# A change to a kernel

A Trainium2 kernel in raw Bass. Each change is traced through the code before it is run; then its result is given, and at the end why.

## The inputs

From the reference program:

~~~python
D_MODEL = 2048
BATCH = 1
SEQ = 512
DEPTH = 1
CHUNK = 64
W_A = D_MODEL // 2
W_B = D_MODEL // 2
D_MIX = W_A + W_B
H_A = 8
D_K = W_A // H_A
D_V = W_A // H_A
CONV_WIDTH = 31
N_IN = 4 * W_A + 3 * W_B
EPS = 1e-6
LB_FLOOR = 1e-30
kernel_name = "hgrn2_conformer_hybrid_trunk"
_drawn_inputs = setup_inputs
def setup_inputs(seed: int = 0) -> dict:
    key = jax.random.key(seed)
    ks = jax.random.split(key, 12)
    f32 = jnp.float32
    x = jax.random.normal(ks[0], (BATCH, SEQ, D_MODEL), f32)
    pre_norm_g = 1.0 + 0.05 * jax.random.normal(ks[1], (DEPTH, D_MODEL), f32)
    post_norm_g = 1.0 + 0.05 * jax.random.normal(ks[2], (DEPTH, D_MODEL), f32)
    w_in = jax.random.normal(ks[3], (DEPTH, D_MODEL, N_IN), f32) * D_MODEL ** -0.5
    lb_logits = 0.5 * jax.random.normal(ks[4], (DEPTH, W_A), f32)
    hg_norm_g = 1.0 + 0.05 * jax.random.normal(ks[5], (DEPTH, D_V), f32)
    dw_kernel = jax.random.normal(ks[6], (DEPTH, CONV_WIDTH, W_B), f32) * CONV_WIDTH ** -0.5
    dw_bias = 0.02 * jax.random.normal(ks[7], (DEPTH, W_B), f32)
    conv_ln_g = 1.0 + 0.05 * jax.random.normal(ks[8], (DEPTH, W_B), f32)
    conv_ln_b = 0.02 * jax.random.normal(ks[9], (DEPTH, W_B), f32)
    w_out = jax.random.normal(ks[10], (DEPTH, D_MIX, D_MODEL), f32) * D_MIX ** -0.5
    return {"x": x, "pre_norm_g": pre_norm_g, "post_norm_g": post_norm_g, "w_in": w_in,
            "lb_logits": lb_logits, "hg_norm_g": hg_norm_g, "dw_kernel": dw_kernel,
            "dw_bias": dw_bias, "conv_ln_g": conv_ln_g, "conv_ln_b": conv_ln_b, "w_out": w_out}
def setup_inputs(seed=0):
    import zlib
    import numpy as np
    out = dict(_drawn_inputs(seed))
    spreads = {}
    factors = {'dw_bias': 3.836, 'conv_ln_g': 2.777, 'conv_ln_b': 7.651}
    for name, (base, spread) in spreads.items():
        noise = np.random.default_rng([zlib.crc32(name.encode()), seed]).standard_normal(out[name].shape)
        drawn = base * np.exp(spread * noise) if base else spread * noise
        out[name] = __import__('jax').numpy.asarray(drawn.astype(out[name].dtype))
    for name, factor in factors.items():
        out[name] = (out[name] * factor).astype(out[name].dtype)
    return out
~~~

## The kernel

This version passes the check below. Parts that the changes do not touch are left out, as marked.

~~~python
from contextlib import ExitStack
import concourse.bass as bass
from concourse import mybir
def build_layer(nc, x, pre_norm_g, post_norm_g, w_in, lb_logits, hg_norm_g, dw_kernel, dw_bias,
                conv_ln_g, conv_ln_b, w_out, out):
    fp32, fp32r, i8 = mybir.dt.float32, mybir.dt.float32r, mybir.dt.int8
    ALU, ACT, AX = mybir.AluOpType, mybir.ActivationFunctionType, mybir.AxisListType
    ds = bass.ds
    P = 128
    _, T, D = x.shape
    W_A = lb_logits.shape[1]
    W_B = dw_bias.shape[1]
    TAPS = dw_kernel.shape[1]
    H = W_A // P
    J = W_B // P
    KT = D // P
    HK = KT // 2
    TT = T // P
    UW = HK * P
    RING = 4
# ... lines 21 to 24 left out
    AHEAD = 2
    CONV_T, HEAD_T = 3, 4
    CONV_U, HEAD_U = 2 * CONV_T, 2 * HEAD_T
    N_HEAD = J * CONV_U
    N_OUT = N_HEAD + H * HEAD_U
    CHUNKS = D // 512
    OUT_U = (W_A + W_B) // (2 * P)
    N_END = N_OUT + CHUNKS * OUT_U
# ... lines 33 to 36 left out
    LEVELS = [64, 32, 16, 8, 4, 2]
    NL = len(LEVELS)
    COPIES = NL + 1
    WHOLE = 2
    HALF = T // 2
    PAIRS = [0, 1, 2] + [H // 2 + q for q in range(J // 2)] + [3]
    MIX_AT = [2 * q + r for q in PAIRS for r in range(2)]
    ctx = ExitStack()
    with ctx:
        def sb(name, shape, dt=fp32):
            return ctx.enter_context(nc.sbuf_tensor(name, shape, dt))
        def sems(names):
            return [ctx.enter_context(nc.semaphore(n)) for n in names.split()]
        h_hi = sb("h_hi", [P, KT * T], fp32r)
        h_lo = sb("h_lo", [P, KT * T], fp32r)
        w_raw = sb("w_raw", [P, RING * UW])
        w_hi = sb("w_hi", [P, RING * UW], fp32r)
        w_lo = sb("w_lo", [P, RING * UW], fp32r)
        mix = sb("mix", [P, KT * T])
        gates = sb("gates", [P, J * T])
        work = sb("work", [P, 21 * T])
        def part(n, k=1):
            return work[:, n * T:(n + k) * T]
        t1, t2, t3, t4 = (part(n) for n in range(4))
        bcum, key, qry, kmod = (part(n) for n in range(4, 8))
# ... lines 62 to 67 stand in the diff
        grow = work[0:KT, 0:P]
# ... lines 69 to 76 stand in the diff
        HGC = NPAR * J
        tap = sb("tap", [P, 2 * (TAPS + 1)])
        lnp = sb("lnp", [P, 2])
        lbw = sb("lbw", [P, 4 * H])
        lbp = sb("lbp", [P, 3 * H])
        hcur = sb("hcur", [P, 3])
        ebl = sb("ebl", [P, TT])
        ssq = sb("ssq", [P, TT * CHUNKS])
# ... lines 85 to 90 stand in the diff
        def x_banks(tt):
            return bank(0, 4) if tt == 1 else bank(4, 4)
        def x_half(tt, half):
            return mix[:, tt * D + half * UW:tt * D + (half + 1) * UW].rearrange("p (k t) -> p k t", t=P)
        def h_half(h, tt, half):
            return h[:, :].rearrange("p (k t) -> p k t", t=T)[:, half * HK:(half + 1) * HK, tt * P:(tt + 1) * P]
        LV0, LV1, XB, OB = bank(4), bank(5), bank(6), bank(7)
        (x_in0, x_in1, x_in2, x_in3, gain_in, par_in, res_in, stored) = sems(
            "x_in0 x_in1 x_in2 x_in3 gain_in par_in res_in stored")
        x_in = [x_in0, x_in1, x_in2, x_in3]
        raw_in = sems("raw_in0 raw_in1 raw_in2 raw_in3")
        (hi_done, lo_done, unit_done) = sems("hi_done lo_done unit_done")
        (pool_c, ident_ready, masks_ready, par_t, par_ready, lb_v, lb_s) = sems(
            "pool_c ident_ready masks_ready par_t par_ready lb_v lb_s")
        (gain_t, gain_col, eps_ready, x_ss, x_rst, x_scaled, x_tr, x_norm, x_hi, x_lo) = sems(
            "gain_t gain_col eps_ready x_ss x_rst x_scaled x_tr x_norm x_hi x_lo")
        (ug_s, ug_taken, glu_ready, u_taken, gb_taken, tap_ready, tap_done, ysum_done) = sems(
            "ug_s ug_taken glu_ready u_taken gb_taken tap_ready tap_done ysum_done")
        (mean_done, cen_done, csq_done, vacc_done, var_done, lnr_s) = sems(
            "mean_done cen_done csq_done vacc_done var_done lnr_s")
        (ln_x, ln_v, ln_s, ln_sig) = sems("ln_x ln_v ln_s ln_sig")
        (gate_taken, gate_s, gate_ls, gate_sig, gate_ready) = sems(
            "gate_taken gate_s gate_ls gate_sig gate_ready")
        (hc_ready, f_s, f_v, f_la, key_ready, q_taken, v_taken) = sems(
            "hc_ready f_s f_v f_la key_ready q_taken v_taken")
        (pair_d, pair_e, lev_d, lev_e, lev_ready, kdec_e, kdec_ready, qdec_e, qdec_ready, ebl_ready) = sems(
# ... lines 117 to 124 stand in the diff
        def cut(t, m, odd):
            return t.rearrange("p (g two m) -> p g two m", two=2, m=m)[:, :, odd, :]
        def pair_exp(first):
# ... lines 128 to 133 stand in the diff
        def run_pairs(m):
            return [(2 * m * r, m * r) for r in range(P // (2 * m))]
        def held(eng, value):
            return value if isinstance(value, int) else eng.to_reg(value)
        @block.sync
        def _(sp):
            def load_unit(n, slot, src, width):
                sp.dma_start(w_raw[:, slot * UW:(slot + 1) * UW].rearrange("p (k c) -> p k c", c=width),
                             src.rearrange("(k p) c -> p k c", p=P)).then_inc(raw_in[slot], 16)
            def in_unit(n, slot, half, col):
                load_unit(n, slot, w_in[0, half * UW:(half + 1) * UW, ds(col, P)], P)
            def conv_loads(i, first=False):
                for r in range(2):
                    for s in range(CONV_U):
# ... lines 148 to 152 left out
                        if first and m == RING:
                            par_loads()
                        if not (first and m < RING):
                            cut_before = held(sp, n - RING + 1)
                            sp.wait_ge(raw_in[m % RING], 16)
                            sp.wait_ge(lo_done, cut_before)
                        in_unit(n, m % RING, s % 2, CONV_COLS[s // 2] + (2 * i + r) * P)
# ... lines 160 to 175 left out
            with sp.Fori(0, H) as h:
                for u in range(HEAD_U):
                    n = N_HEAD + HEAD_U * h + u
                    cut_before = held(sp, n - RING + 1)
                    sp.wait_ge(raw_in[u % RING], 16)
                    sp.wait_ge(lo_done, cut_before)
                    in_unit(n, u % RING, u % 2, HEAD_COLS[u // 2] + h * P)
            with sp.Fori(0, CHUNKS) as c:
                for s in range(OUT_U):
                    n = N_OUT + OUT_U * c + s
                    cut_before = held(sp, n - RING + 1)
                    sp.wait_ge(raw_in[s % RING], 16)
                    sp.wait_ge(lo_done, cut_before)
                    load_unit(n, s % RING, w_out[0, 2 * P * PAIRS[s]:2 * P * (PAIRS[s] + 1), ds(c * 512, 512)], 512)
            parts = 0
            for tt in range(TT):
# ... lines 192 to 196 left out
        @block.gpsimd
        def _(pool):
            g = nc.gpsimd
            count = [0]
            def link(ins):
# ... lines 202 to 208 stand in the diff
            link(g.memset(mask[:], 1))
            def lo_unit(n, s):
                pool.wait_ge(hi_done, n + 1)
                a = slice(s * UW, (s + 1) * UW)
                g.tensor_tensor(w_lo[:, a], w_raw[:, a], w_hi[:, a].bitcast(fp32), ALU.subtract).then_inc(lo_done, 1)
# ... lines 214 to 225 stand in the diff
                                           channel_multiplier=1)
                return g.affine_select(out=w, in_=w, pattern=then, compare_op=ALU.is_ge, fill=0.0, base=base,
                                       channel_multiplier=-1)
            PEEL = 3
            for n in range(PEEL * RING):
                lo_unit(n, n % RING)
                if 4 <= n < 4 + NL - WHOLE + 1:
                    link(mask_step(n - 4, False))
                    link(mask_step(n - 4, True))
            g.memset(probs, 0.0).then_inc(masks_ready, 1)
            with pool.Fori(PEEL, N_END // RING) as i:
                for s in range(RING):
                    lo_unit(RING * i + s, s)
# ... lines 239 to 246 stand in the diff
                A(w_hi[:, a], w_raw[:, a], ACT.Copy).then_inc(hi_done, 1)
            def softplus_of_abs(src, tmp, sem, base):
                A(tmp, src, ACT.Abs).then_inc(sem, 1)
                act.wait_ge(sem, base + 1)
                A(tmp, tmp, ACT.Exp, scale=-1.0).then_inc(sem, 1)
                act.wait_ge(sem, base + 2)
# ... lines 253 to 262 left out
            def x_hi_part(tt, half):
                act.wait_ge(x_norm, 2 * tt + half + 1)
                A(h_half(h_hi, tt, half), x_half(tt, half), ACT.Copy).then_inc(x_hi, 1)
# ... lines 266 to 268 left out
            hi_unit(0, 0, 0, first=True)
            x_hi_part(0, 0)
            hi_unit(1, 1, 0, first=True)
# ... lines 272 to 275 left out
            hi_unit(2, 2, 0, first=True)
            x_stats(3)
            hi_unit(3, 3, 0, first=True)
# ... lines 279 to 282 left out
            A(lbw[:, 0:H], lbw[:, 0:H], ACT.Exp).then_inc(lb_s, 1)
            act.wait_ge(lb_v, 5)
            A(lbp[:, 0:H], lbw[:, H:2 * H], ACT.Ln, scale=-1.0, bias=1.0).then_inc(lb_s, 1)
            A(lbw[:, 3 * H:4 * H], lbw[:, 2 * H:3 * H], ACT.Ln).then_inc(lb_s, 1)
            def take_gb(j):
                act.wait_ge(unit_done, CONV_U * (j + 1))
                A(gates[:, ds(j * T, T)], bank(gb_bank[0]), ACT.Copy).then_inc(gb_taken, 1)
            def conv_channel(j, r, q0, first, start):
                for s in range(CONV_U):
                    m = CONV_U * r + s + AHEAD
                    if not (start and m < RING):
                        hi_unit(CONV_U * j + s + AHEAD, m % RING, q0 + m // RING)
# ... lines 295 to 311 left out
            def ln_square(j):
# ... lines 313 to 315 left out
                A((t1, t2)[j % 2], mix[:, (H + j) * T:(H + j + 1) * T], ACT.Square).then_inc(csq_done, 1)
# ... lines 317 to 321 left out
            def ln_tile(j, s):
                if s == 0:
                    act.wait_ge(ln_v, 7 * j + 2)
                    A(t3, t1, ACT.Abs).then_inc(ln_s, 1)
                    A(t4, gates[:, ds(j * T, T)], ACT.Abs).then_inc(ln_s, 1)
# ... lines 327 to 333 left out
            def own(h, u, first):
                base = N_HEAD + HEAD_U * h
                if u == 2:
                    act.wait_ge(unit_done, base + 2)
                    if not first:
                        act.wait_ge(head_done, h - 1) if not isinstance(h, int) or h > 1 else None
# ... lines 340 to 351 left out
                if u == 4:
                    act.wait_ge(unit_done, base + 4)
                    if not first:
                        act.wait_ge(lev_done, 4 * h - 3)
                    A(qry, bank(1), ACT.Copy, scale=Q_SCALE).then_inc(q_taken, 1)
# ... lines 357 to 359 left out
                if u == 5:
# ... lines 361 to 364 left out
                    A(cut(kmod, 1, 1), cut(kmod, 1, 1), ACT.Exp).then_inc(lev_e, 1)
                    A(cut(kmod, 1, 0), cut(key, 1, 0), ACT.Copy).then_inc(lev_e, 1)
                    if not first:
                        act.wait_ge(st_done, h)
                        act.wait_ge(st_v, 3 * h)
                    for c in range(TT - 1):
                        A(kdec[:, c * P:(c + 1) * P], bcum[:, c * P:(c + 1) * P], ACT.Exp, scale=-1.0,
                          bias=bcum[:, (c + 1) * P - 1:(c + 1) * P]).then_inc(kdec_e, 1)
                    A(ebl[:, 0:TT - 1], bcum.rearrange("p (c t) -> p c t", t=P)[:, 0:TT - 1, P - 1], ACT.Exp).then_inc(ebl_ready, 1)
                if u == 6:
                    if not first:
                        act.wait_ge(o_done, h)
                    A(qdec[:, P:T], bcum[:, P:T], ACT.Exp).then_inc(qdec_e, 1)
                    act.wait_ge(unit_done, base + 6)
                    A(vals, bank(0), ACT.Copy).then_inc(v_taken, 1)
                    act.wait_ge(pair_d, h + 1)
                    A(pair_exp(first), pair_exp(first), ACT.Exp).then_inc(pair_e, 1)
            def late(g, u, first):
                if u == 0:
                    act.wait_ge(unit_done, N_HEAD + HEAD_U * (g + 1))
                    if not first:
                        act.wait_ge(head_done, g)
                    A(sgate, bank(1), ACT.Copy).then_inc(gate_taken, 1)
                    act.wait_ge(gate_taken, g + 1)
                    softplus_of_abs(sgate, t4, gate_s, 3 * g)
                if u == 1:
                    act.wait_ge(vt_done, g + 1)
                    A(vals, XB, ACT.Copy).then_inc(vt_taken, 1)
                    act.wait_ge(gate_ls, g + 1)
                    A(t4, t4, ACT.Exp).then_inc(gate_sig, 1)
                if u == 2:
                    act.wait_ge(kt_done, g + 1)
                    A(kdec[:, 0:T - P], XB[:, 0:T - P], ACT.Copy).then_inc(kt_taken, 1)
                if u == 6:
                    act.wait_ge(o_done, g + 1)
# ... lines 400 to 413 stand in the diff
                    gb_bank[0] = 1
                    take_gb(J - 1)
                own(0, u, True)
                if u >= 6:
                    for j in range(J // 2 * (u - 6), J // 2 * (u - 5)):
# ... lines 419 to 425 stand in the diff
                    own(h, u, False)
                    if u in (4, 5):
                        ln_tile(h - 1, u - 4)
            head_rest(1, True)
            with act.Fori(2, H) as h:
                head_rest(h, False)
            def mix_hi(at):
                m = MIX_AT[at]
                act.wait_ge(unit_done, N_OUT - 1 if at < HK else N_OUT)
                if m < H:
                    act.wait_ge(head_done, m + 1)
                else:
# ... lines 438 to 451 stand in the diff
                out_hi(0, s)
                late(H - 1, s, False)
                if s in (2, 3):
                    ln_tile(J - 1, s - 2)
                for at in {0: (6, 7), 1: (8, 9), 2: (10, 11), 3: (12,), 5: (13, 14), 7: (15,)}.get(s, ()):
                    mix_hi(at)
                if s == 5:
                    act.dma_start(gates[:, 0:D], post_norm_g[0].partition_broadcast(P)).then_inc(gain_in, 16)
            for c in range(1, CHUNKS):
                for s in range(OUT_U):
                    out_hi(c, s)
                    if c == 1 and s == 0:
                        act.wait_ge(mlo_done, KT)
                        for tt in range(TT):
# ... lines 466 to 469 left out
            for tt in range(TT):
                take_sq(CHUNKS - 1, tt)
                act.wait_ge(y_ssum, tt + 1)
                A(rst[:, tt:tt + 1], rst[:, TT + tt:TT + tt + 1], ACT.Ln, scale=1.0 / D, bias=EPSB).then_inc(y_rs, 1)
# ... lines 474 to 476 left out
        def _(dve):
# ... lines 478 to 481 left out
            def x_scale(tt):
                dve.wait_ge(x_rst, tt + 1)
                for half in range(2):
                    a = mix[:, tt * D + half * UW:tt * D + (half + 1) * UW]
                    V.tensor_scalar(a, a, rst[:, tt:tt + 1], None, ALU.mult).then_inc(x_scaled, 1)
            def x_gain(tt, half):
                dve.wait_ge(x_tr, 2 * tt + half + 1)
                g = gcol[:, half * HK:(half + 1) * HK].rearrange("p (k one) -> p k one", one=1)
                V.tensor_tensor(x_half(tt, half),
                                x_banks(tt)[:, half * UW:(half + 1) * UW].rearrange("p (k t) -> p k t", t=P),
                                g.broadcast_to([P, HK, P]), ALU.mult).then_inc(x_norm, 1)
            def x_lo_part(tt, half):
                dve.wait_ge(x_hi, 2 * tt + half + 1)
                V.tensor_tensor(h_half(h_lo, tt, half), x_half(tt, half), h_half(h_hi, tt, half).bitcast(fp32),
                                ALU.subtract).then_inc(x_lo, 1)
            dve.wait_ge(gain_t, 1)
            V.tensor_copy(gcol, bank(0)[:, 0:KT]).then_inc(gain_col, 1)
            dve.wait_ge(gain_col, 1)
            x_scale(0)
            x_gain(0, 0)
            x_scale(1)
            x_gain(0, 1)
            x_gain(1, 0)
# ... lines 505 to 519 left out
            V.tensor_tensor(lbw[:, 0:H], lgt, lgt, ALU.subtract).then_inc(lb_v, 1)
            dve.wait_ge(lb_s, 1)
            V.reciprocal(lbw[:, H:2 * H], lbw[:, 0:H]).then_inc(lb_v, 1)
            dve.wait_ge(lb_v, 2)
            V.tensor_tensor(lbw[:, 0:H], lbw[:, 0:H], lbw[:, H:2 * H], ALU.mult).then_inc(lb_v, 1)
            dve.wait_ge(lb_v, 3)
            V.tensor_tensor(lbw[:, H:2 * H], lbw[:, 0:H], lbw[:, 0:H], ALU.subtract).then_inc(lb_v, 1)
            dve.wait_ge(lb_v, 4)
            V.tensor_scalar(lbw[:, 2 * H:3 * H], lbw[:, H:2 * H], LB_FLOOR, 2.0 ** 50, ALU.max, ALU.mult).then_inc(lb_v, 1)
            dve.wait_ge(lb_s, 3)
            V.tensor_scalar(lbp[:, H:2 * H], lbw[:, 3 * H:4 * H], LN2_50, None, ALU.subtract).then_inc(lb_v, 1)
            dve.wait_ge(lb_v, 6)
            V.tensor_tensor(lbp[:, 2 * H:3 * H], lbp[:, 0:H], lbp[:, H:2 * H], ALU.subtract).then_inc(lb_v, 1)
            def conv_taps(j, r, a, b):
                acc = bank(2 + r)
                tp = tap[:, r * (TAPS + 1):(r + 1) * (TAPS + 1)]
                for w in range(a, b):
                    src = apad[r][:, w:w + T]
                    if w == 0:
                        V.tensor_scalar(acc, src, tp[:, 0:1], tp[:, TAPS:TAPS + 1], ALU.mult, ALU.add).then_inc(tap_done, 1)
                    else:
                        dve.wait_ge(tap_done, TAPS * j + w)
                        dst = acc if w < TAPS - 1 else mix[:, ds((H + j) * T, T)]
                        V.scalar_tensor_tensor(dst, src, tp[:, w:w + 1], acc, ALU.mult, ALU.add).then_inc(tap_done, 1)
            def add_to_sum(j, first):
                dve.wait_ge(tap_done, TAPS * (j + 1))
                y = mix[:, ds((H + j) * T, T)]
# ... lines 547 to 556 left out
            def conv_channel(j, r, first, second):
                for s in range(CONV_U):
                    if s == 2:
                        dve.wait_ge(ug_s, 3 * (j + 1))
                        V.scalar_tensor_tensor(glu, bank((3 * r) % 2), 0.0, glu, ALU.min, ALU.subtract).then_inc(ug_taken, 1)
# ... lines 562 to 578 left out
            def centre():
                dve.wait_ge(mean_done, 1)
                for j in range(J):
                    y = mix[:, (H + j) * T:(H + j + 1) * T]
# ... lines 583 to 592 left out
            def ln_tile(j, s, first):
                y = mix[:, ds((H + j) * T, T)]
# ... lines 595 to 603 left out
                if s == 1:
                    dve.wait_ge(ln_s, 4 * (j + 1))
                    V.scalar_tensor_tensor(t3, t1, 0.0, t3, ALU.min, ALU.subtract).then_inc(ln_v, 1)
                    V.scalar_tensor_tensor(t4, gb, 0.0, t4, ALU.min, ALU.subtract).then_inc(ln_v, 1)
                    dve.wait_ge(ln_v, 7 * j + 4)
                    V.tensor_tensor(t3, t3, t4, ALU.add).then_inc(ln_v, 1)
# ... lines 610 to 614 left out
            def own(h, u, first):
                base = N_HEAD + HEAD_U * h
                if u == 2:
                    if not first:
                        dve.wait_ge(f_la, 3 * h)
                    V.tensor_copy(hcur[:, :], lbp[:, :].rearrange("p (n j) -> p n j", j=H)[:, :, h]).then_inc(hc_ready, 1)
                    dve.wait_ge(f_s, 3 * (h + 1))
                    V.scalar_tensor_tensor(t2, bank(0), 0.0, t1, ALU.min, ALU.subtract).then_inc(f_v, 1)
                    V.scalar_tensor_tensor(t3, bank(0), 0.0, t1, ALU.max, ALU.add).then_inc(f_v, 1)
                if u == 3:
# ... lines 625 to 633 left out
                    for c in range(TT):
                        v = slice(c * P, (c + 1) * P)
                        V.tensor_tensor_scan(bcum[:, v], ones[:, :], t2[:, v], 0.0, ALU.mult, ALU.add).then_inc(f_v, 1)
                    dve.wait_ge(f_v, 8 * h + 8)
                    level_diffs(0, 4)
                if u == 4:
                    level_diffs(4, 6)
                    V.tensor_tensor(cut(kmod, 1, 1), cut(bcum, 1, 0), cut(bcum, 1, 1), ALU.subtract).then_inc(lev_d, 1)
# ... lines 642 to 646 left out
                if u == 6:
# ... lines 648 to 650 left out
                    V.tensor_tensor(cut(kmod, 1, 1), cut(kmod, 1, 1), cut(key, 1, 1), ALU.mult)
# ... lines 652 to 655 left out
                    V.tensor_tensor(pair_exp(first), cut(bcum, 1, 1)[:, :, 0], cut(bcum, 1, 0)[:, :, 0], ALU.subtract).then_inc(pair_d, 1)
                if u == 7:
# ... lines 658 to 661 left out
                    odd = cut(qry, 1, 1)[:, :, 0]
                    V.tensor_tensor(odd, odd, pair_exp(first), ALU.mult).then_inc(lev_ready, 1)
            def level_diffs(a, b):
                for n in range(a, b):
                    m = LEVELS[n]
                    even, odd = cut(bcum, m, 0), cut(bcum, m, 1)
                    ref = even[:, :, m - 1:m].broadcast_to([P, T // (2 * m), m])
                    V.tensor_tensor(cut(lev[n], m, 0), ref, even, ALU.subtract)
                    V.tensor_tensor(cut(lev[n], m, 1), odd, ref, ALU.subtract).then_inc(lev_d, 1)
            def level_times(h, a, b, odd, what):
                for n in range(a, b):
                    m = LEVELS[n]
                    dve.wait_ge(lev_e, 8 * h + n + 1)
                    V.tensor_tensor(cut(lev[n], m, odd), cut(lev[n], m, odd), cut(what, m, odd), ALU.mult)
            def take_scores(g, k, src):
                if k:
                    copied = held(dve, COPIES * g + k)
# ... lines 679 to 685 stand in the diff
                    for s, o in run_pairs(m):
                        ins = V.tensor_copy(probs[s:s + m, :].rearrange("p (c t) -> p c t", t=P)[:, :, s + m:s + 2 * m],
# ... lines 688 to 695 stand in the diff
                    V.scalar_tensor_tensor(t4, sgate, 0.0, t4, ALU.min, ALU.subtract).then_inc(gate_ls, 1)
                if u == 2:
                    dve.wait_ge(gate_sig, g + 1)
                    V.tensor_tensor(sgate, sgate, t4, ALU.mult).then_inc(gate_ready, 1)
                if 1 <= u <= 4:
                    scored = held(dve, 4 * g + u)
                    used = held(dve, g)
                    dve.wait_ge(masks_ready, 1)
                    dve.wait_ge(lev_done, scored)
                    if u == 1 and not first:
                        dve.wait_ge(o_done, used)
                    for k, src in ((0, LV0),) if u == 1 else ((2 * u - 3, LV0), (2 * u - 2, LV1)):
                        take_scores(g, k, src)
                if u == 4:
                    dve.wait_ge(st_done, g + 1)
                    if not first:
                        dve.wait_ge(o_done, g)
                    V.tensor_copy(state[:, 0:P], XB[:, 0:P]).then_inc(st_v, 1)
                    dve.wait_ge(ebl_ready, g + 1)
                    for c in range(1, TT - 1):
# ... lines 716 to 721 stand in the diff
                    dve.wait_ge(on_done, g + 1)
                    dve.wait_ge(gate_ready, g + 1)
                    V.scalar_tensor_tensor(mix[:, ds(g * T, T)], t1, par[:, HGC:HGC + 1], sgate, ALU.mult, ALU.mult).then_inc(head_done, 1)
            for u in range(HEAD_U):
                if u < 4:
# ... lines 727 to 733 left out
            def head_rest(h, first):
                for u in range(HEAD_U):
                    late(h - 1, u, first)
# ... lines 737 to 740 left out
            with dve.Fori(2, H) as h:
                head_rest(h, False)
            def mix_lo(at):
                m = MIX_AT[at]
                dve.wait_ge(mhi_done, at + 1)
# ... lines 746 to 752 stand in the diff
                V.tensor_tensor(mix[:, tt * D + c * 512:tt * D + (c + 1) * 512], bank(4 * (c % 2) + tt),
                                gates[:, c * 512:(c + 1) * 512], ALU.mult).then_inc(y_taken, 1)
            for at in range(6):
                mix_lo(at)
            for s in range(OUT_U):
                late(H - 1, s, False)
                if s in (2, 3, 4):
                    ln_tile(J - 1, s - 2, False)
                for at in {0: (6, 7), 1: (8, 9), 2: (10, 11), 3: (12,), 5: (13, 14), 7: (15,)}.get(s, ()):
                    mix_lo(at)
            dve.wait_ge(gain_in, 32)
            for c in range(CHUNKS - 1):
                for tt in range(TT):
# ... lines 766 to 774 stand in the diff
                    y = mix[:, tt * D + a:tt * D + b]
                    V.scalar_tensor_tensor(y, y, rst[:, tt:tt + 1], work[:, 4 * T + tt * D + a:4 * T + tt * D + b],
                                           ALU.mult, ALU.add).then_inc(y_out, 1)
        @block.tensor
        def _(pe):
            mm = nc.tensor.matmul
            pe.wait_ge(ident_ready, 1)
# ... lines 782 to 795 left out
            def project_half(n, th):
# ... lines 797 to 800 left out
                for lo in range(2):
                    if lo:
                        pe.wait_ge(x_lo, 2 * half + 2 if th == 0 else 2 * TT)
                    for k in range(HK):
                        kt = half * HK + k
                        wh = w_hi[:, n * UW + k * P:n * UW + (k + 1) * P]
                        wl = w_lo[:, n * UW + k * P:n * UW + (k + 1) * P]
                        hh, hl = h_hi[:, kt * T:(kt + 1) * T][:, v], h_lo[:, kt * T:(kt + 1) * T][:, v]
                        if lo:
                            ins = mm(bank(b)[:, v], wh, hl, start=False, stop=kt == KT - 1)
                        else:
                            mm(bank(b)[:, v], wh, hh, start=kt == 0, stop=False)
                            mm(bank(b)[:, v], wl, hh, start=False, stop=False)
# ... lines 814 to 825 left out
            last = 3 * J + 1
            nc.tensor.transpose(bank(2)[:, 0:P], stage[:, 0:P], ident[:, :])
            nc.tensor.transpose(bank(2)[:, P:2 * P], stage[:, P:2 * P], ident[:, :])
            nc.tensor.transpose(bank(2)[:, 2 * P:2 * P + last], stage[0:last, 2 * P:3 * P], ident[0:last, 0:last]).then_inc(par_t, 1)
            project_half(3, 0)
            for n in range(RING):
                project_half(n, 1)
            def project(n, slot, half, b):
                pe.wait_ge(lo_done, n + 1)
                for k in range(HK):
                    kt = half * HK + k
                    wh = w_hi[:, slot * UW + k * P:slot * UW + (k + 1) * P]
                    wl = w_lo[:, slot * UW + k * P:slot * UW + (k + 1) * P]
                    hh, hl = h_hi[:, kt * T:(kt + 1) * T], h_lo[:, kt * T:(kt + 1) * T]
                    mm(bank(b), wh, hh, start=kt == 0, stop=False)
                    mm(bank(b), wh, hl, start=False, stop=False)
                    ins = mm(bank(b), wl, hh, start=False, stop=kt == KT - 1)
                ins.then_inc(unit_done, 1)
            def conv_channel(j, r, first):
                for s in range(CONV_U):
# ... lines 846 to 851 left out
                    if first and s < RING:
                        continue
                    project(CONV_U * j + s, (CONV_U * r + s) % RING, s % 2, (3 * r + s // 2) % 2)
            conv_channel(0, 0, True)
            conv_channel(1, 1, False)
            with pe.Fori(1, J // 2) as i:
                conv_channel(2 * i, 0, False)
                conv_channel(2 * i + 1, 1, False)
            def slot(g, u, first):
                if u == 0:
                    pe.wait_ge(lev_ready, g + 1)
                    if not first:
                        pe.wait_ge(probs_done, COPIES * g)
                    for c in range(TT):
                        v = slice(c * P, (c + 1) * P)
                        ins = mm(LV0[:, v], kmod[:, v], qry[:, v], start=True, stop=True)
                    ins.then_inc(lev_done, 1)
                    pe.wait_ge(v_taken, g + 1)
                    if not first:
                        pe.wait_ge(rs_s, 2 * g)
                    for c in range(TT):
                        ins = nc.tensor.transpose(XB[:, c * P:(c + 1) * P], vals[:, c * P:(c + 1) * P], ident[:, :])
                    ins.then_inc(vt_done, 1)
                if 1 <= u <= 3:
                    pe.wait_ge(probs_done, COPIES * g + 2 * u - 1)
                    for n in (2 * u - 2, 2 * u - 1):
                        m = LEVELS[n]
                        for c in range(TT):
                            v, odd = slice(c * P, (c + 1) * P), slice(c * P // 2, (c + 1) * P // 2)
                            lv = (LV0, LV1)[n % 2][:, odd]
                            if n < WHOLE:
                                for s, o in run_pairs(m):
                                    ins = mm(lv[s:s + m, o:o + m], lev[n][:, v][:, s:s + m],
                                             lev[n][:, v][:, s + m:s + 2 * m], start=True, stop=True)
                                continue
                            ins = mm(lv.rearrange("p (g m) -> p g m", m=m), lev[n][:, v],
                                     cut(lev[n][:, v], m, 1), start=True, stop=True)
                    ins.then_inc(lev_done, 1)
                if u == 1:
                    pe.wait_ge(vt_taken, g + 1)
                    pe.wait_ge(kdec_ready, g + 1)
                    for c in range(TT - 1):
                        ins = nc.tensor.transpose(XB[:, c * P:(c + 1) * P], kdec[:, c * P:(c + 1) * P], ident[:, :])
                    ins.then_inc(kt_done, 1)
                if u == 3:
                    pe.wait_ge(kt_taken, g + 1)
                    for c in range(TT - 1):
                        v = slice(c * P, (c + 1) * P)
                        ins = mm(XB[:, v], kdec[:, v], vals[:, v], start=True, stop=True)
                    ins.then_inc(st_done, 1)
                if u == 5:
                    pe.wait_ge(probs_done, COPIES * (g + 1))
                    pe.wait_ge(st_v, (TT - 1) * (g + 1))
                    pe.wait_ge(qdec_ready, g + 1)
                    if not first:
                        pe.wait_ge(head_done, g)
                    for c in range(TT):
                        v = slice(c * P, (c + 1) * P)
                        ins = mm(OB[:, v], vals[:, v], probs[:, v], start=True, stop=c == 0)
                        if c:
# ... lines 912 to 919 stand in the diff
                        pe.wait_ge(u_taken, J) if first else pe.wait_ge(v_taken, h)
                    if u == 2:
                        pe.wait_ge(gb_taken, J) if first else pe.wait_ge(gate_taken, h)
                    if u == 4:
                        pe.wait_ge(f_v, 8 * h + 2)
                    if u == 6:
                        pe.wait_ge(q_taken, h + 1)
                    project(N_HEAD + HEAD_U * h + u, u % RING, u % 2, (u // 2) % 2)
                    if not first:
                        slot(h - 1, u, second)
                    if first and u == 4:
                        pe.wait_ge(ysum_done, J)
                        mm(bank(2), ones[:, :], lnr, start=True, stop=True).then_inc(mean_done, 1)
                    if first and u == HEAD_U - 1:
                        pe.wait_ge(vacc_done, J)
                        mm(bank(3), ones[:, :], t3, start=True, stop=True).then_inc(var_done, 1)
            head(0, True, False)
            head(1, False, True)
            with pe.Fori(2, H) as h:
                head(h, False, False)
            def out_products(c, s, tt):
                for k in range(2):
                    a = slice((2 * s + k) * T + tt * P, (2 * s + k) * T + (tt + 1) * P)
                    w = slice((s % RING) * UW + k * 512, (s % RING) * UW + (k + 1) * 512)
                    o = bank(4 * (c % 2) + tt)
                    mm(o, h_hi[:, a], w_hi[:, w], start=s == 0 and k == 0, stop=False)
                    mm(o, h_hi[:, a], w_lo[:, w], start=False, stop=False)
                    ins = mm(o, h_lo[:, a], w_hi[:, w], start=False, stop=s == OUT_U - 1 and k == 1)
                return ins
            for c in range(CHUNKS):
                for s in range(OUT_U):
                    n = N_OUT + OUT_U * c + s
                    if N_END - n <= RING:
                        break
                    if c == 0:
                        slot(H - 1, s, False)
                    if c == 0 and s == 0:
                        pe.wait_ge(gate_taken, H)
                    if s == 0 and c >= 2:
                        pe.wait_ge(y_sq, TT * (c - 1))
                    pe.wait_ge(lo_done, n + 1)
                    if c == 0:
                        pe.wait_ge(mlo_done, 2 * s + 2)
                    for tt in range(TT):
                        ins = out_products(c, s, tt)
                        if s == OUT_U - 1 and tt < TT - 1:
                            ins.then_inc(y_mm, 1)
                    ins.then_inc(unit_done, 1)
            for tt in range(TT):
                for s in range(OUT_U - RING, OUT_U):
                    pe.wait_ge(lo_done, N_END - OUT_U + s + 1)
                    ins = out_products(CHUNKS - 1, s, tt)
                ins.then_inc(y_mm, 1)
_INS = ["x", "pre_norm_g", "post_norm_g", "w_in", "lb_logits", "hg_norm_g", "dw_kernel", "dw_bias",
        "conv_ln_g", "conv_ln_b", "w_out"]
def kernel(**inputs):
# ... lines 976 to 980 left out
    for name in _INS:
        a = np.ascontiguousarray(inputs[name])
        arrays[f"in_{name}"] = a
        args.append(nc.dram_tensor(f"in_{name}", a.shape, mybir.dt.from_np(a.dtype), kind="ExternalInput").ap())
    shape = inputs["x"].shape
    args.append(nc.dram_tensor("out_y", shape, mybir.dt.float32, kind="ExternalOutput").ap())
# ... lines 987 to 989 left out
~~~

## The check

Each version is built for the chip and then run in the instruction-level simulator with its race detector on. The run must end, and the outputs must be finite and agree with the reference within bounds. A version can fail by a data race, a semaphore race, a deadlock, NaN or inf, wrong values, a read of memory that it has not written, or a refusal by the build. The simulator fills memory that was never written with NaN and refuses most reads of bytes that still belong to an earlier tile.

## Change 1, to the kernel above

~~~diff
--- before.py
+++ after.py
@@ -62,6 +62,10 @@
         lev = [part(8 + n) for n in range(NL)]
         kdec, qdec, vals, probs, sgate, lnr = (part(n) for n in range(14, 20))
         state = part(20)
+        SQ_U = 6
+        sq_slot = (SQ_U + 3) % RING
+        sq_hi = w_hi[:, sq_slot * UW:sq_slot * UW + T]
+        sq_lo = w_hi[:, sq_slot * UW + T:sq_slot * UW + 2 * T]
         PADW = TAPS - 1 + T
         apad = [work[:, 10 * T + r * PADW:10 * T + (r + 1) * PADW] for r in range(2)]
         glu = kdec
@@ -69,8 +73,9 @@
         gcol = work[:, T:T + KT]
         stage = work[:, 4 * T:4 * T + 3 * P]
         ident = sb("ident", [P, P])
-        ones = sb("ones", [P, P])
-        mask = sb("mask", [P, (NL - WHOLE) * HALF + T], i8)
+        ones_r = sb("ones", [P, P], fp32r)[:, :]
+        ones = ones_r.bitcast(fp32)
+        mask = sb("mask", [P, (NL - WHOLE) * P // 2 + P], i8)
         NPAR = TAPS + 4
         par = sb("par", [P, NPAR * J + 1])
         par3 = par[:, 0:NPAR * J].rearrange("p (n j) -> p n j", j=J)
@@ -85,6 +90,7 @@
         rst = sb("rst", [P, 2 * TT])
         epsb = sb("epsb", [P, 1])
         EPSB = epsb[:, 0:1]
+        near_mask = mask[:, (NL - WHOLE) * P // 2:]
         banks = ctx.enter_context(nc.psum_tensor("banks", [P, 8 * 512], fp32))
         def bank(n, k=1):
             return banks[:, n * 512:(n + k) * 512]
@@ -117,8 +123,8 @@
             "pair_d pair_e lev_d lev_e lev_ready kdec_e kdec_ready qdec_e qdec_ready ebl_ready")
         (lev_done, vt_done, vt_taken, kt_done, kt_taken, probs_done) = sems(
             "lev_done vt_done vt_taken kt_done kt_taken probs_done")
-        (st_done, st_v, o_done, osq_done, norm_done, rs_s, on_done, head_done) = sems(
-            "st_done st_v o_done osq_done norm_done rs_s on_done head_done")
+        (st_done, st_v, o_done, osq_done, osq_hi, norm_done, rs_s, on_done, head_done) = sems(
+            "st_done st_v o_done osq_done osq_hi norm_done rs_s on_done head_done")
         (mhi_done, mlo_done, y_mm, y_taken, y_sq, y_ssum, y_rs, y_out) = sems(
             "mhi_done mlo_done y_mm y_taken y_sq y_ssum y_rs y_out")
         block = ctx.enter_context(nc.Block())
@@ -128,6 +134,8 @@
             return (t4 if first else t2)[:, 0:HALF]
         def runs(t, m):
             return t.rearrange("p (g m) -> p g m", m=m)
+        def every_block(m):
+            return m.rearrange("p (one t) -> p one t", one=1).broadcast_to([P, TT, m.shape[1]])
         def out_parts(tt):
             w = 512 if tt == TT - 1 else D
             return [(a, a + w) for a in range(0, D, w)]
@@ -202,7 +210,7 @@
                 count[0] += 1
                 ins.then_inc(pool_c, 1)
                 pool.wait_ge(pool_c, count[0])
-            link(g.memset(ones[:], 1.0))
+            link(g.memset(ones_r, 1.0))
             link(g.memset(ident[:], 1.0))
             g.affine_select(out=ident[:], in_=ident[:], pattern=[[-1, P]], compare_op=ALU.is_equal,
                             fill=0.0, base=0, channel_multiplier=1).then_inc(ident_ready, 1)
@@ -214,12 +222,12 @@
             def mask_step(n, second):
                 if n < NL - WHOLE:
                     m = LEVELS[WHOLE + n]
-                    w = mask[:, n * HALF:(n + 1) * HALF].rearrange("p (b g m) -> p b g m", b=TT, m=m)
-                    first, then = [[0, TT], [-2 * m, P // (2 * m)], [0, m]], [[0, TT], [2 * m, P // (2 * m)], [0, m]]
+                    w = mask[:, n * P // 2:(n + 1) * P // 2].rearrange("p (g m) -> p g m", m=m)
+                    first, then = [[-2 * m, P // (2 * m)], [0, m]], [[2 * m, P // (2 * m)], [0, m]]
                     base = m - 1
                 else:
-                    w = mask[:, (NL - WHOLE) * HALF:(NL - WHOLE) * HALF + T].rearrange("p (b g m) -> p b g m", b=TT, m=2)
-                    first, then = [[0, TT], [-2, P // 2], [0, 2]], [[0, TT], [2, P // 2], [1, 2]]
+                    w = near_mask.rearrange("p (g m) -> p g m", m=2)
+                    first, then = [[-2, P // 2], [0, 2]], [[2, P // 2], [1, 2]]
                     base = 0
                 if not second:
                     return g.affine_select(out=w, in_=w, pattern=first, compare_op=ALU.is_ge, fill=0.0, base=0,
@@ -239,8 +247,10 @@
         @block.scalar
         def _(act):
             A = nc.scalar.activation
-            def hi_unit(n, slot, q, first=False):
+            def hi_unit(n, slot, q, first=False, squares=None):
                 act.wait_ge(raw_in[slot], 16 * (q + 1))
+                if squares is not None:
+                    act.wait_ge(norm_done, squares)
                 if not first:
                     act.wait_ge(unit_done, n - RING + 1)
                 a = slice(slot * UW, (slot + 1) * UW)
@@ -400,14 +410,17 @@
                     act.wait_ge(gate_ready, g + 1)
                     act.wait_ge(ln_v, 7 * g + 6)
                     A(t4, OB, ACT.Square).then_inc(osq_done, 1)
+                    act.wait_ge(osq_done, 2 * g + 1)
+                    A(sq_hi, t4, ACT.Copy).then_inc(osq_hi, 1)
                 if u == 7:
                     act.wait_ge(norm_done, g + 1)
                     A(t1, XB, ACT.Ln, scale=1.0 / P, bias=EPSB).then_inc(rs_s, 1)
                     act.wait_ge(rs_s, 2 * g + 1)
                     A(t1, t1, ACT.Exp, scale=-0.5).then_inc(rs_s, 1)
-            def head_step(h, u, q0):
+            def head_step(h, u, q0, squares=None):
                 base = N_HEAD + HEAD_U * h
-                hi_unit(base + u + AHEAD, (u + AHEAD) % RING, q0 + (u + AHEAD) // RING)
+                hi_unit(base + u + AHEAD, (u + AHEAD) % RING, q0 + (u + AHEAD) // RING,
+                        squares=squares if u == SQ_U + 1 else None)
             for u in range(HEAD_U):
                 head_step(0, u, N_HEAD // RING)
                 if u == 0:
@@ -419,7 +432,7 @@
                         ln_square(j)
             def head_rest(h, first):
                 for u in range(HEAD_U):
-                    head_step(h, u, N_HEAD // RING + 2 * h)
+                    head_step(h, u, N_HEAD // RING + 2 * h, squares=h)
                     if first and u == 0:
                         ln_rstd()
                     late(h - 1, u, first)
@@ -438,14 +451,17 @@
                     act.wait_ge(ln_v, 7 * (m - H + 1))
                 A(h_hi[:, at * T:(at + 1) * T], mix[:, m * T:(m + 1) * T], ACT.Copy).then_inc(mhi_done, 1)
             def take_sq(c, tt):
-                act.wait_ge(y_taken, TT * c + tt + 1)
+                if c < CHUNKS - 1:
+                    act.wait_ge(y_taken, TT * c + tt + 1)
+                else:
+                    act.wait_ge(y_mm, (TT - 1) * c + tt + 1)
                 if c:
                     act.wait_ge(y_sq, TT * (c - 1) + tt + 1)
                 A(part(tt), bank(4 * (c % 2) + tt), ACT.Square, accum_out=ssq[:, tt * CHUNKS + c:tt * CHUNKS + c + 1]).then_inc(y_sq, 1)
             def out_hi(c, s):
                 n = N_OUT + OUT_U * c + s + AHEAD
                 if n < N_END:
-                    hi_unit(n, n % RING, n // RING)
+                    hi_unit(n, n % RING, n // RING, squares=H if (c, s) == (0, SQ_U + 1) else None)
             for at in range(6):
                 mix_hi(at)
             for s in range(OUT_U):
@@ -679,7 +695,8 @@
                     dve.wait_ge(masks_ready, 1)
                     dve.wait_ge(probs_done, copied)
                 if k == 0:
-                    V.copy_predicated(probs, mask[:, (NL - WHOLE) * HALF:(NL - WHOLE) * HALF + T], src).then_inc(probs_done, 1)
+                    V.copy_predicated(probs.rearrange("p (c t) -> p c t", t=P), every_block(near_mask),
+                                      src.rearrange("p (c t) -> p c t", t=P)).then_inc(probs_done, 1)
                     return
                 m = LEVELS[k - 1]
                 if k <= WHOLE:
@@ -688,8 +705,10 @@
                                             src[s:s + m, 0:HALF].rearrange("p (c t) -> p c t", t=P // 2)[:, :, o:o + m])
                     ins.then_inc(probs_done, 1)
                     return
-                V.copy_predicated(cut(probs, m, 1), runs(mask[:, (k - 1 - WHOLE) * HALF:(k - WHOLE) * HALF], m),
-                                  runs(src[:, 0:HALF], m)).then_inc(probs_done, 1)
+                n = k - 1 - WHOLE
+                V.copy_predicated(probs.rearrange("p (c g two m) -> p c g two m", c=TT, two=2, m=m)[:, :, :, 1, :],
+                                  every_block(mask[:, n * P // 2:(n + 1) * P // 2]).rearrange("p c (g m) -> p c g m", m=m),
+                                  src[:, 0:HALF].rearrange("p (c g m) -> p c g m", c=TT, m=m)).then_inc(probs_done, 1)
             def late(g, u, first):
                 if u == 1:
                     dve.wait_ge(gate_s, 3 * (g + 1))
@@ -716,6 +735,9 @@
                         dve.wait_ge(st_v, (TT - 1) * g + c)
                         V.scalar_tensor_tensor(state[:, c * P:(c + 1) * P], state[:, (c - 1) * P:c * P], ebl[:, c:c + 1],
                                                XB[:, c * P:(c + 1) * P], ALU.mult, ALU.add).then_inc(st_v, 1)
+                if u == 6:
+                    dve.wait_ge(osq_hi, g + 1)
+                    V.tensor_tensor(sq_lo, t4, sq_hi.bitcast(fp32), ALU.subtract).then_inc(osq_done, 1)
                 if u == 7:
                     dve.wait_ge(rs_s, 2 * (g + 1))
                     V.tensor_tensor(t1, OB, t1, ALU.mult).then_inc(on_done, 1)
@@ -746,7 +768,9 @@
                 a = slice(at * T, (at + 1) * T)
                 V.tensor_tensor(h_lo[:, a], mix[:, m * T:(m + 1) * T], h_hi[:, a].bitcast(fp32), ALU.subtract).then_inc(mlo_done, 1)
             def take_y(c, tt):
-                if tt < TT - 1 or c == CHUNKS - 1:
+                if c == CHUNKS - 1:
+                    dve.wait_ge(y_sq, TT * c + tt + 1)
+                elif tt < TT - 1:
                     dve.wait_ge(y_mm, (TT - 1) * c + tt + 1)
                 else:
                     dve.wait_ge(unit_done, N_OUT + OUT_U * (c + 1))
@@ -766,9 +790,9 @@
                     take_y(c, tt)
             dve.wait_ge(res_in, 16 * TT)
             for tt in range(TT):
-                take_y(CHUNKS - 1, tt)
                 dve.wait_ge(y_sq, TT * (CHUNKS - 1) + tt + 1)
                 V.tensor_reduce(rst[:, TT + tt:TT + tt + 1], ssq[:, tt * CHUNKS:(tt + 1) * CHUNKS], AX.X, ALU.add).then_inc(y_ssum, 1)
+                take_y(CHUNKS - 1, tt)
                 dve.wait_ge(y_rs, 2 * (tt + 1))
                 dve.wait_ge(y_taken, TT * (CHUNKS - 1) + tt + 1)
                 for a, b in out_parts(tt):
@@ -912,8 +936,9 @@
                             ins = mm(OB[:, v], state[:, (c - 1) * P:c * P], qdec[:, v], start=False, stop=True)
                     ins.then_inc(o_done, 1)
                 if u == 6:
-                    pe.wait_ge(osq_done, g + 1)
-                    mm(XB, ones[:, :], t4, start=True, stop=True).then_inc(norm_done, 1)
+                    pe.wait_ge(osq_done, 2 * (g + 1))
+                    mm(XB, ones_r, sq_hi, start=True, stop=False)
+                    mm(XB, ones_r, sq_lo, start=False, stop=True).then_inc(norm_done, 1)
             def head(h, first, second):
                 for u in range(HEAD_U):
                     if u == 0:
~~~

### Trace

1. Hunks in order.
   - Names: `SQ_U = 6`, `sq_slot = 1`; `sq_hi` and `sq_lo` are the two halves of `w_hi` slot 1.
   - `ones` becomes an fp32r tensor with an fp32 view; `mask` shrinks to one block; `near_mask` is added.
   - Semaphore `osq_hi` is added, and `every_block` broadcasts a mask over TT.
   - Pool: the memset goes through `ones_r`, and the mask patterns lose the block dim.
   - ACT: `hi_unit` takes `squares` and waits on `norm_done`. `late` u=6 copies t4 to `sq_hi`. `head_step`, `head_rest` and `out_hi` pass `squares`.
   - ACT: the last chunk's `take_sq` waits on `y_mm`.
   - DVE: `copy_predicated` is reshaped, `late` u=6 writes `sq_lo`, and `take_y` waits on `y_sq` in the last chunk. The reduce moves ahead of `take_y`.
   - PE: the u=6 norm is two fp32r matmuls into XB, waiting for `osq_done` 2(g+1).

2. Sizes. D=2048, T=512, P=128, so KT=16, HK=8, UW=1024=2T. The two halves fill slot 1 exactly, columns 1024 to 2047. N_HEAD=8*6=48 and N_OUT=48+64=112, both multiples of 4, so unit offset u lies in slot u%4. Slot 1 holds offsets 1, 5 and 9.

3. Masks. (NL-WHOLE)*P//2 = 4*64 = 256 columns plus 128. In `mask_step`, step n writes 64 columns as (P/2m, m), and -2m steps with m-wide runs match the old pattern without its block dim. DVE reads `[P, 4, g, m]` views. For m=16, k=3: probs is 4*4*2*16=512 columns, index 1 of `two` leaves [P,4,4,16], the mask gives 64 columns as 4x16, and src gives 256 as 4x4x16. Shapes agree. For k=0 all three are [P,4,128]. The writes precede `masks_ready`, on which `dve.wait_ge(masks_ready, 1)` waits.

4. `ones` users. The scan reads `ones[:, :]` and the mean and variance matmuls read `ones`, all as fp32 through the bitcast. The new norm reads `ones_r` with `sq_hi`, fp32r on both sides. `sq_lo` is a view of `w_hi`, also fp32r, written by DVE, which may write SBUF. The DVE subtract reads t4 and `sq_hi`, both at partition 0, so their quadrants match.

5. Does `osq_done` keep its counts? Per head g, ACT's Square gives 2g+1 and DVE's subtract 2g+2. The subtract waits for `osq_hi` g+1, whose Copy waited for `osq_done` 2g+1. The next Square comes after ACT's u=7 wait on `norm_done` g+1, which PE raises only after 2(g+1). At g=0 the values are 1, 2; at g=3, 7, 8; at g=7, 15, 16. The increments are ordered.

6. Is the refill of slot 1 held until the norm has read it? `head_step` at u=7 converts offset 9, slot 1, with `squares=h`; `late(h-1, 6)` leads to `norm_done` h. For h=1 the wait is 1, for h=7 it is 7. The final one is `out_hi(0, 7)`, n=121, slot 1, with `squares=H`=8, met by `late(7, 6)`. For h=0 no squares exist. No cycle appears: the norm matmul at PE slot u=6 does not need unit offset 9.

7. Is slot 1 free when `sq_hi` is written inside the head loop? ACT at h, u=6 waits `act.wait_ge(o_done, g + 1)`. In `head`, `project(...)` for u=5 is issued before `slot(h - 1, u, second)`, which raises `o_done` at u=5. The Trainium skill's TensorE page says that matmuls start and complete in program order, so unit base+5 has been read. Pool's read of `w_hi` slot 1 for that unit is covered by PE's `lo_done` wait. For h=1, 4 and 7 the slot is free.

8. The same question for the last head, g=7, whose `late` runs in the output phase. PE's loop there runs in the other order:
   `if c == 0: slot(H - 1, s, False)`, then `pe.wait_ge(lo_done, n + 1)`, then `out_products(c, s, tt)`.
   At s=5, `slot(7, 5)` raises `o_done` to 8. Only afterwards do the matmuls of unit 117 read `w_hi` columns `(s % RING) * UW`, slot 1: four tt, two k, with `w_hi` an operand of two of each three matmuls. So `o_done` 8 does not cover them.

9. Do other ACT waits before that write cover unit 117? At s=6, `out_hi(0, 6)` is n=120, slot 0, waiting for `unit_done` 120-4+1=117. Unit n raises the count to n+1, so 117 means unit 116 (s=4) is complete; unit 117 would need 118. Its `raw_in[0]` wait rests on SP's `lo_done` wait of 117, also no proof. At s=5 ACT ran `mix_hi(13)` and `mix_hi(14)`: m=15 and 6, waiting for `unit_done` 112, `ln_v` 56 and `head_done` 7. Nothing there depends on unit 117.

10. `late(7, 6)` itself waits for `o_done` 8, `gate_ready` 8 and `ln_v` 55, then does the Square and the Copy after `osq_done` 15. `gate_ready` 8 comes from DVE at s=2, and `ln_v` 55 from `ln_tile(J-1, ...)` on DVE by s=4. DVE's chain to those points passes `gate_sig`, `lev_done`, `st_done` and ln semaphores, all produced before PE's s=5 products. No path exists. The new `squares` wait protects only the later refill, at s=7.

11. Size of the overlap. After `o_done` 8, PE has 24 matmuls of 512 columns for unit 117, about 0.2 µs each when warm, so some 5 µs. ACT needs two activations over 512 columns, about 0.6 µs each, before the copy has finished writing slot 1 columns 0 to 511. DVE's `sq_lo` write to the other half has the same gap, since it waits only on `osq_hi` 8. PE's slot 6, which reads the squares, comes after the products, so nothing pushes ACT behind them.

12. Remaining places. `take_sq` for c=3 waits for `y_mm` 9+tt+1: PE gives 3 per chunk for c=0 to 2, then 4, ending at 13. `take_y` then waits for `y_sq` 12+tt+1, so ACT and DVE do not read the bank together. The moved reduce waits for the same value and needs no `y_taken`. t4's reader on DVE is covered by ACT's `norm_done` wait at u=7. These close.

13. Weighing. The only fault found is an unordered overwrite of `w_hi` slot 1 by ACT, and by DVE for its second half, against PE's unit 117 reads for head 7. The missing ordering exists on every schedule and the times favour a real overlap. Damaged weights would give wrong values as well, but the race detector meets the access pair first. The forecast is a data race.

Verdict before the run: it fails with a data race (chance of passing: 4 in 100).

### Result

The version was refused by the build.

~~~text
AssertionError: memset: ap has dtype dt.float32r, which MEMSET cannot write (the compiler back end fails NEFF generation with NCC_IXCG864, an ISA check); memset a float32 bitcast of the access pattern instead, ap.bitcast(dt.float32), which fills it with the constant's float32 bits (a float32r matmul truncates the low 12 mantissa bits of whatever the tile holds)
  line 1012, in kernel: build_layer(nc, *args)
  line 205, in build_layer: @block.gpsimd
  line 213, in _: link(g.memset(ones_r, 1.0))
~~~

## Trying a fix

The message refuses `link(g.memset(ones_r, 1.0))`, at its line 213, reached through lines 205 and 1012: MEMSET cannot write dt.float32r. The change gave `ones_r` that dtype and redirected the fill from `ones`. The fill must use the float32 view; 1.0 has no set bits among the low 12 mantissa bits that the matmul truncates. `ones_r` must remain fp32r for the norm. It is the only printed memset of an fp32r view. Steps 8 to 10 found a second fault that this refusal hides: `o_done` 8 precedes the reads of `w_hi` slot 1 by unit 117. The copy into `sq_hi` needs `unit_done` at 48 + 8 * (g + 1) + 6, which is 118 for g = 7. One ACT wait also covers `sq_lo`, because DVE waits for `osq_hi`.

~~~diff
--- before.py
+++ after.py
@@ -211,5 +211,5 @@
                 ins.then_inc(pool_c, 1)
                 pool.wait_ge(pool_c, count[0])
-            link(g.memset(ones_r, 1.0))
+            link(g.memset(ones, 1.0))
             link(g.memset(ident[:], 1.0))
             g.affine_select(out=ident[:], in_=ident[:], pattern=[[-1, P]], compare_op=ALU.is_equal,
@@ -412,4 +412,5 @@
                     A(t4, OB, ACT.Square).then_inc(osq_done, 1)
                     act.wait_ge(osq_done, 2 * g + 1)
+                    act.wait_ge(unit_done, N_HEAD + HEAD_U * (g + 1) + SQ_U)
                     A(sq_hi, t4, ACT.Copy).then_inc(osq_hi, 1)
                 if u == 7:
~~~

The fill now has dtype float32 and covers the same bytes, so the refusal should go. The new wait is already met at `o_done` for g = 0 to 6, since PE projects offset 5 first. For g = 7 it asks for 118, which PE raises at s = 5, before its slot 6 needs the squares, so no cycle arises. What remains is a build rule on the reshaped predicated copies or the fp32r pair, which the early refusal could have hidden. A pass is likely. Chance of passing: 83 in 100.

The patched version passed the check.

The run confirms that the build accepts the float32 fill and that the check passes with both edits; it was not run on a chip. The patch cures the fault. No run tested the new `unit_done` wait alone. That wait keeps the last head's copy into `sq_hi` from overlapping the products of unit 117. Alternatively, PE could issue `slot(H - 1, 5, False)` after those products.

## Why change 1 failed

The rule that decides the case comes from the build's own message: a memset may not write an fp32r access pattern, but may fill a float32 view of the same bytes. The assertion fires while `build_layer` traces the kernel, before any ordering is examined. Before the change, `ones` was a plain fp32 tensor, so its memset was legal. The norm matmul then read `t4` directly, and no square was stored in a weight slot.

On a chip. The build refuses this version, so no program exists and nothing reaches a chip.

The trace in hindsight. Step 4 states nothing false but left a gap. It listed the readers of `ones` and the new `ones_r`, and checked the writer of `sq_lo`, but not the writer of `ones_r`. Step 1 had noted that the memset goes through `ones_r`, and no later step asked whether a memset may write fp32r. Step 13 is the false one: it forecast a data race and said that the race detector meets the access pair first, although the build refuses the memset before any race can be met.

The race of steps 8 to 11 was never run by itself: the refusal stopped the first version, and the patched version already has the wait. Recounted from the code, it stands. For head 7, PE raises `o_done` 8 before its products of unit 117 read slot 1, and `unit_done` 117 covers only up to unit 116. In the patched version ACT waits for `unit_done` 118, which PE raises with the last product of unit 117, before ACT writes `sq_hi`. DVE's write of `sq_lo` follows through `osq_hi`.

To carry over. When a change retypes a tensor to fp32r, check for every instruction that writes it, the memset that fills it included, whether it may write that dtype. A memset may fill the same bytes through a float32 view.
